# A change to a kernel

A Trainium2 kernel in raw Bass. Each change is traced through the code before it is run; then its result is given, and at the end why.

## The inputs

From the reference program:

~~~python
D_MODEL = 1024
BATCH = 1
SEQ = 256
DEPTH = 2
M_HEADS = 4
M_HEAD_DIM = 128
M_WIDTH = M_HEADS * M_HEAD_DIM
M_CONV = 4
M_CHUNK = 128
M_INIT = -1e30
ROPE_DIM = 64
ROPE_THETA = 10000.0
S_HEADS = 8
S_HEAD_DIM = ROPE_DIM
S_WIDTH = S_HEADS * S_HEAD_DIM
S_KV_RANK = 256
IDX_HEADS = 4
IDX_DIM = ROPE_DIM
IDX_TOPK_MAX = 256
S_QBLOCK = 64
DA_HEADS = 4
DA_HEAD_DIM = ROPE_DIM
DA_V_DIM = 2 * DA_HEAD_DIM
DA_WIDTH = DA_HEADS * DA_V_DIM
DA_QBLOCK = 128
N_BRANCH = 3
BRANCH_WIDTH = 512
FF_DIM = ((8 * D_MODEL + 3 * 256 - 1) // (3 * 256)) * 256
EPS = 1e-6
_SEG_SIZES = (
    2 * M_WIDTH,
    M_WIDTH,
    M_WIDTH,
    2 * M_HEADS,
    S_WIDTH,
    S_KV_RANK,
    IDX_HEADS * IDX_DIM,
    IDX_DIM,
    IDX_HEADS,
    2 * DA_HEADS * DA_HEAD_DIM,
    2 * DA_HEADS * DA_HEAD_DIM,
    DA_WIDTH,
    N_BRANCH * D_MODEL,
)
IN_COLS = sum(_SEG_SIZES)
RET_HEADS = 4
RET_QK_DIM = D_MODEL // RET_HEADS
RET_V_DIM = 2 * RET_QK_DIM
RET_V_TOTAL = RET_HEADS * RET_V_DIM
def setup_inputs(seed=0):
    out = dict(first_inputs(seed))
    for name, value in second_inputs(seed + 1).items():
        if name != "x":
            out[name + "_2"] = value
    return out
def setup_inputs(seed=0):
    import zlib
    import numpy as np
    out = dict(_drawn_inputs(seed))
    spreads = {}
    factors = {'b_gate': 2.691,
     'dsa_kv_norm_g': 3.349,
     'dsa_q_norm_g': 3.19,
     'dsa_k_norm_g': 8.0,
     'norm_ffn0_2': 3.4,
     'norm_final_2': 22.844,
     'norm_mix0_2': 4.488,
     'norm_mix1_2': 8.0,
     'norm_ffn1_2': 64.0}
    for name, (base, spread) in spreads.items():
        noise = np.random.default_rng([zlib.crc32(name.encode()), seed]).standard_normal(out[name].shape)
        drawn = base * np.exp(spread * noise) if base else spread * noise
        out[name] = __import__('jax').numpy.asarray(drawn.astype(out[name].dtype))
    for name, factor in factors.items():
        out[name] = (out[name] * factor).astype(out[name].dtype)
    return out
~~~

## The kernel

This version passes the check below. Parts that the changes do not touch are left out, as marked.

~~~python
import math
from contextlib import ExitStack
import numpy as np
import concourse.bass as bass
from concourse import mybir
F32 = mybir.dt.float32
F32R = mybir.dt.float32r
I32 = mybir.dt.int32
ALU = mybir.AluOpType
ACT = mybir.ActivationFunctionType
AX = mybir.AxisListType
P = 128
D = 1024
KT = D // P
SEQ = 256
TT = SEQ // P
DEPTH = 2
HALF = 512
# ... lines 19 to 35 left out
RING = 6
# ... lines 37 to 66 left out
class Signal:
    def __init__(self, name, sem):
        self.name, self.sem = name, sem
        self.marked, self.seen = 0, {}
    def tick(self, n=1):
        self.marked += n
        return n
class Engine:
    def __init__(self, eng, name, points):
        self.eng, self.name = eng, name
# ... lines 77 to 80 left out
    def latest(self, sig):
        return sig.marked
# ... lines 83 to 85 left out
def build(nc, a, out, token_rows, expert_rows):
    ctx = ExitStack()
    with ctx:
        def sb(name, shape, dt=F32):
            return ctx.enter_context(nc.sbuf_tensor(name, shape, dt))
        def signal(name):
            return Signal(name, ctx.enter_context(nc.semaphore(name)))
# ... lines 93 to 100 left out
        with ExitStack() as room:
            ring_low = room.enter_context(nc.sbuf_tensor("ring_low", [P, RING, UNIT], F32R))
# ... lines 103 to 114 left out
        tmp = sb("tmp", [P, 4, HALF])
# ... lines 116 to 148 left out
        with ExitStack() as mixers:
            def mx(name, shape):
                return mixers.enter_context(nc.sbuf_tensor(name, shape, F32))
# ... lines 152 to 163 left out
        with ExitStack() as ffns:
            def fx(name, shape, dt=F32R):
                return ffns.enter_context(nc.sbuf_tensor(name, shape, dt))
            parts = fx("parts", [P, 2, KT + 4, SEQ])
# ... lines 168 to 172 left out
        def hidden(i, late):
            return late_hidden[i] if late else parts[:, i, KT:KT + 4, :]
        def overlay(name, skip, shape, dt=F32):
            with ExitStack() as room:
                if skip:
                    room.enter_context(nc.sbuf_tensor(name + "_skip", [P, skip // 4], F32))
                return room.enter_context(nc.sbuf_tensor(name, shape, dt))
# ... lines 180 to 208 left out
        rope_cos = tmp[:, 2, :].rearrange("p (a t d) -> p a t d", a=4, t=TT)
        rope_sin = tmp[:, 3, :].rearrange("p (a t d) -> p a t d", a=4, t=TT)
        bank = [ctx.enter_context(nc.psum_tensor(f"bank{i}", [P, HALF], F32)) for i in range(8)]
# ... lines 212 to 233 left out
        params = signal("params_loaded")
        bias_high = signal("gate_bias_high")
        bias_made = signal("gate_bias_parts")
        stored = signal("stored")
        used = signal("weights_used")
        for_act = signal("bank_for_act")
        for_dve = signal("bank_for_dve")
        act_freed = signal("act_emptied")
        dve_freed = signal("dve_emptied")
        high_act = signal("weights_high")
        half_high = signal("half_unit_high")
        half_low = signal("half_unit_low")
        low_made = signal("weights_low")
        column_high = signal("column_unit_high")
        column_low = signal("column_unit_low")
        mix_high_made = signal("mixer_inputs_high")
        gate_in_low = signal("gate_inputs_low")
        head_sums = signal("head_squares_summed")
        rope_tables = signal("rope_tables_with_gains")
# ... lines 253 to 255 left out
        dve_step = signal("dve_step")
# ... lines 257 to 310 left out
        def place(n, shape):
            k, c = shape
            return ring[:, n % RING, 0:k * c].rearrange("p (k c) -> p k c", k=k)
        def place_split(m, shape):
            k, c = shape
# ... lines 316 to 328 left out
        def column_place(unit, k=1, width=UNIT):
            chunk, i = unit
            p = high_places[COLUMNS[chunk].split()[i]]
            if len(p.shape) == 2:
# ... lines 333 to 357 left out
        def _(eng):
            pe = Engine(eng, "pe", points)
            issued = [0]
            n_split = [0]
# ... lines 362 to 366 left out
            last_bank = [None]
            half_added = [0, 0]
            open_banks = set()
            place_free, place_read, place_taken, column_unit = {}, {}, [], {}
            low_in = [None]
            def take(shape):
                n = issued[0]
                issued[0] += 1
                eng.wait_ge(loaded[n % RING].sem, 16 * (n // RING + 1))
                return place(n, shape)
            def take_split(shape):
                issued[0] += 1
                n_split[0] += 1
                unit_of_split.append(issued[0] - 1)
                unit_read.append((low_made, n_split[0]))
                eng.wait_ge(low_made.sem, n_split[0])
                return place_split(n_split[0] - 1, shape)
            def new_stage():
                half_free.extend(split_read[max(m for m in range(n_split[0]) if split_place(m) == half_place(h) // 2)]
                                 for h in range(n_half[0], n_half[0] + HALVES))
            def take_half(j, by_column):
                if j == 0:
                    issued[0] += 1
                h = n_half[0]
                n_half[0] += 1
                unit_of_half.append((issued[0] - 1, j, by_column))
                if len(half_free) <= h:
                    half_free.append(half_read[h - HALVES])
                if j == 1:
                    unit_read.append((half_low, h + 1))
                eng.wait_ge(half_low.sem, h + 1)
                return place_half(h, by_column)
            def take_column(shape, chunk):
# ... lines 400 to 403 left out
                column_free.append(place_read.get(name, []) + place_free.pop(name, []))
                k, width = shape
                unit_of_column.append((n, shape, (chunk, i)))
                place_taken.append(name)
                eng.wait_ge(column_low.sem, len(unit_of_column))
                low = ring_low[:, n % RING, 0:k * width].rearrange("p (t c) -> p t c", t=TT)
                return [v.rearrange("p t (k c) -> p t k c", c=width) for v in (column_place((chunk, i), k, width), low)]
            def row(w, k):
                return w[:, k // w.shape[2], k % w.shape[2], :]
            def half_done(ins=None, sig=None):
                if ins is not None:
                    ins.then_inc(used.sem, used.tick())
                half_read.append((sig or used, (sig or used).marked))
# ... lines 417 to 427 left out
            def hand(ins, b, who):
                sig, banks = (for_act, act_banks) if who == "act" else (for_dve, dve_banks)
                ins.then_inc(sig.sem, sig.tick())
                banks.append(b)
                last[b] = [(act_freed if who == "act" else dve_freed, sig.marked)]
# ... lines 433 to 435 left out
            def mm(o, l, r, first, final, **kw):
                return nc.tensor.matmul(o, l, r, start=first, stop=final, **kw)
            def point(name):
                points.setdefault(name, []).append(
                    {act_freed.name: for_act.marked, dve_freed.name: for_dve.marked})
            def read(ins, units):
                if ins is not None:
                    ins.then_inc(used.sem, used.tick())
                    unit_read.extend([(used, used.marked)] * units)
            def read_by(sig, units):
                unit_read.extend([(sig, sig.marked)] * units)
            def columns_done(sig, units):
                read_by(sig, units)
                for _ in range(units):
                    place_read[place_taken.pop(0)] = [(sig, sig.marked)]
            def split_done(sig, units):
                split_read.extend([(sig, sig.marked)] * units)
            def mm3(o, l, r, first, final):
                mm(o, l(0), r(0), first, False)
                mm(o, l(0), r(1), False, False)
                return mm(o, l(1), r(0), False, final)
            def transposes(src_of, n_src, who, pool=ALL, rows=P):
                b = fill(pool)
                for i in range(n_src):
                    ins = nc.tensor.transpose(bank[b][:, i * P:i * P + rows], src_of(i), ident[0:rows, 0:rows])
                hand(ins, b, who)
                last_bank[0] = b
            def filler(products, pool):
                if products:
                    b = fill(pool)
                    for _ in range(products):
                        mm(bank[b][:, :], ident, const[:, 0:HALF], True, True)
# ... lines 468 to 485 left out
            def tile_row(tt):
                eng.wait_ge(tile_rstd.sem, pe.next(tile_rstd))
                for g in range(2):
                    b = fill(ALL)
                    hand(mm(bank[b][:, 0:P], xsum[:, 3, tt:tt + 1].broadcast_to([P, P]), ident, True, True), b, "dve")
# ... lines 491 to 493 left out
            def give_low(b):
                last[b].append((x_low, x_low.marked + x_low.tick()))
                low_banks.append(b)
# ... lines 497 to 501 left out
            def turn_residual(h, pool=None):
                eng.wait_ge(dve_freed.sem, half_added[h])
                turn_input(x, (2 * h, 2 * h + 1), pool or (HIGH if h else ALL))
                if h == 0:
                    inputs_at[0] = x_low.marked - 1
            def input_ready(k):
                if inputs_at[0] and k % 2 == 0:
                    eng.wait_ge(x_low.sem, inputs_at[0] + k // 2)
                if k == KT - 1:
                    inputs_at[0] = 0
            def feature_split(who):
                b = fill(ALL)
                for f in range(2):
                    w = take_half(f, True)
                    for k in range(KT):
                        input_ready(k)
                        ins = mm3(bank[b][:, f * SEQ:(f + 1) * SEQ], lambda i: w[i][:, k, :],
# ... lines 519 to 523 left out
            def feature_split_first(who):
# ... lines 525 to 527 left out
                for first in (0, KT // 2):
                    for f in range(2):
                        if first == 0:
                            w.append(take_half(f, True))
                        for k in range(first, first + KT // 2):
                            input_ready(k)
                            ins = mm3(bank[b[f]][:, f * SEQ:(f + 1) * SEQ], lambda i: w[f][i][:, k, :],
# ... lines 535 to 541 left out
            def chunk_split(who, after_first=None):
                b = [fill(ALL) for _ in range(TT)]
                open_banks.update(b)
                for k2 in range(KT // 2):
                    w = [v.rearrange("p (k c) -> p k c", k=2) for v in take_half(k2 % 2, False)]
                    ins = []
                    for tt in range(TT):
                        for k in (2 * k2, 2 * k2 + 1):
                            input_ready(k)
                            ins.append(mm3(bank[b[tt]][:, :], lambda i: xparts[:, i, k, tt * P:(tt + 1) * P],
# ... lines 552 to 554 left out
                    if k2 == 0 and after_first is not None:
# ... lines 556 to 560 left out
            def token_row(r):
                b = fill(ALL)
                for tt in range(TT):
                    ins = mm(bank[b][:, tt * P:(tt + 1) * P], xsum[:, r, tt:tt + 1].broadcast_to([P, P]), ident, True, True)
                hand(ins, b, "dve")
            def to_x_split(lhs, ntile, ready, name="out"):
                bs = [fill(ALL) for _ in range(4)]
                def product(k, w, h, tt):
                    return mm3(bank[bs[2 * h + tt]][:, :], lambda i: lhs(i, k, tt),
# ... lines 570 to 578 left out
                for h in range(2):
# ... lines 580 to 589 left out
                    half_added[h] = for_dve.marked
# ... lines 591 to 600 left out
            def chunk_tiles(n, bias=None):
                views = [take((4, n)), take((4, n))]
                for tt in range(TT):
                    b = fill(ALL)
                    if bias is not None:
                        mm(bank[b][:, 0:n], bias_row[:, bias:bias + 1].broadcast_to([P, P]), bias_parts[:, 0:n], True, False)
                    for k in range(KT):
                        ins = mm(bank[b][:, 0:n], xn_tile(k, tt), views[k // 4][:, k % 4, :],
                                 k == 0 and bias is None, k == KT - 1)
# ... lines 610 to 618 left out
            def split_chunk(n, chunk, bias=None, by_tile=()):
                b = [fill(ALL) for _ in range(TT)]
                open_banks.update(b)
                for u in range(2):
                    if bias is not None and u == 0:
                        for tt in range(TT):
                            mm(bank[b[tt]][:, 0:n], bias_row[:, bias:bias + 1].broadcast_to([P, P]), bias_parts[:, 0:n],
# ... lines 626 to 628 left out
                    for tt in range(TT):
                        c = slice(tt * P, (tt + 1) * P)
                        for k in range(4 * u, 4 * u + 4):
                            ins.append(mm3(bank[b[tt]][:, 0:n], lambda i: mix_part(i, k)[:, c], lambda i: row(w[i], k % 4),
                                           k == 0 and bias is None, k == KT - 1))
# ... lines 634 to 648 left out
            def split_feature_major(who):
                w = [take_column((4, 512), "qk") for _ in range(2)]
                for fp in range(2):
                    b = fill(ALL)
                    for f in range(2):
                        for k in range(KT):
                            c = (2 * fp + f) * P
                            ins = mm3(bank[b][:, f * SEQ:(f + 1) * SEQ], lambda i: row(w[k // 4][i], k % 4)[:, c:c + P],
# ... lines 657 to 660 left out
            def feature_major(who, first):
# ... lines 662 to 664 left out
                for tt in (1, 0):
                    for fp in range(2):
                        if tt == 1:
                            views.append(take((KT, 256)))
                        for f in range(2):
                            c = f * P
                            o = bank[b[fp]][:, f * SEQ + tt * P:f * SEQ + (tt + 1) * P]
                            for k in range(KT):
                                if (fp, f) == (0, 0) and k % 4 == 0:
                                    eng.wait_ge(dve_freed.sem, pe.point("xnT half", dve_freed))
                                ins = mm(o, views[fp][:, k, c:c + P], xn_tile(k, tt), k == 0, k == KT - 1)
# ... lines 676 to 681 left out
                            point("qk")
                open_banks.difference_update(b)
                read_by(for_act if who == "act" else for_dve, 2)
            def tiles(body, big):
                if big is None:
                    body(1)
                else:
                    with eng.If(big):
                        body(1)
                return body(0)
            def gate_or_up(n, who, big=None, between=None, after_unit=None):
                b = [fill(LOW), fill(LOW)]
                shape = (4, 512) if n == 512 else (8, 256)
                for first in range(0, KT, shape[0]):
                    w = take_split(shape)
                    def body(tt):
                        c = slice(tt * P, (tt + 1) * P)
                        ins = []
                        for k in range(first, first + shape[0]):
                            input_ready(k)
                            ins.append(mm3(bank[b[tt]][:, 0:n], lambda i: parts[:, i, k, c],
                                           lambda i: w[i][:, k - first, :], k == 0, k == KT - 1))
                        return ins
                    if big is not None and inputs_at[0]:
                        eng.wait_ge(x_low.sem, inputs_at[0] + (first + shape[0]) // 2 - 1)
                        if first + shape[0] == KT:
                            inputs_at[0] = 0
                    if between is not None and first == 0:
                        body(1)
                        between()
                        ins = body(0)
                    else:
                        ins = tiles(body, big)
                    if first + shape[0] < KT:
                        ins[-1].then_inc(used.sem, used.tick())
                        split_done(used, 1)
                        if after_unit is not None:
                            after_unit()
                hand(ins[0], b[1], who)
                hand(ins[-1], b[0], who)
                split_done(for_act if who == "act" else for_dve, 1)
                point("gate" if who == "act" else "up")
            def turn_hidden(n, big=None, pool=LOW):
                eng.wait_ge(dve_freed.sem, pe.point("up", dve_freed))
                b = [fill(pool), fill(pool)]
                def body(tt):
                    return [nc.tensor.transpose(bank[b[tt]][:, f * P:(f + 1) * P],
                                                hb[:, tt, f * P:(f + 1) * P], ident) for f in range(n // P)]
                ins = tiles(body, big)
# ... lines 731 to 733 left out
                for tt in (1, 0):
                    last[b[tt]].append((hidden_low, hidden_low.marked + hidden_low.tick()))
                    low_banks.append(b[tt])
            def turn_first(n, big=None):
                turn_hidden(n, big, HIGH)
                hidden_at[0] = hidden_low.marked
            def down_split(n, first, ends, big=None, units=(0, 1)):
                eng.wait_ge(hidden_low.sem, hidden_at[0])
                for u in units[:n // 256]:
                    w = take_split((2, 1024))
                    def body(tt):
                        c = slice(tt * P, (tt + 1) * P)
                        return [mm3(bank[4 + 2 * tt + h][:, :], lambda i: hidden(i, ends)[:, f, c],
                                    lambda i: w[i][:, f % 2, h * HALF:(h + 1) * HALF],
                                    first and f == 0, ends and f == n // P - 1)
                                for f in (2 * u, 2 * u + 1) for h in range(2)]
                    ins = tiles(body, big)
                    if not ends or u < n // 256 - 1:
                        ins[-1].then_inc(used.sem, used.tick())
                        split_done(used, 1)
                if ends and n // 256 - 1 in units:
                    who = "dve" if big is None else "act"
                    for i, b in ((0, 6), (1, 7), (2, 4), (3, 5)):
                        hand(ins[i], b, who)
                        if big is None:
                            point("x")
                    split_done(for_dve if big is None else for_act, 1)
            def down_halves(big):
                eng.wait_ge(hidden_low.sem, hidden_at[0])
                w = []
                for h in range(2):
                    for u in range(2):
                        if h == 0:
                            w.append(take_split((2, 1024)))
                        def body(tt):
                            c = slice(tt * P, (tt + 1) * P)
                            return [mm3(bank[4 + 2 * tt + h][:, :], lambda i: hidden(i, True)[:, f, c],
                                        lambda i: w[u][i][:, f % 2, h * HALF:(h + 1) * HALF], False, f == 3)
                                    for f in (2 * u, 2 * u + 1)]
                        ins = tiles(body, big)
                    hand(ins[0], 6 + h, "act")
                    hand(ins[1], 4 + h, "act")
                    point("last y")
                split_done(for_act, 2)
            def before_last(n, n_last, big=None):
                down_split(n, False, False, big, units=(0,))
                turn_hidden(n_last, big)
                down_split(n, False, False, big, units=(1,))
                hidden_at[0] = hidden_low.marked
            def down_by_half(units):
                w = []
                for h in range(2):
                    for j, (n, u, ends) in enumerate(units):
                        if h == 0:
                            if ends:
                                eng.wait_ge(hidden_low.sem, hidden_low.marked)
                            w.append(take_split((2, 1024)))
                        if (h, j) == (1, 1):
                            turn_residual(0, LOW)
                        for tt in range(TT):
                            for f in (2 * u, 2 * u + 1):
                                ins = mm3(bank[4 + 2 * tt + h][:, :], lambda i: hidden(i, ends)[:, f, tt * P:(tt + 1) * P],
                                          lambda i: w[j][i][:, f % 2, h * HALF:(h + 1) * HALF],
                                          False, ends and f == n // P - 1)
# ... lines 798 to 803 left out
                    half_added[h] = for_dve.marked
                split_done(for_dve, 1)
            def down_by_tile(units):
                w = []
                for tt in (1, 0):
                    for j, (n, u, ends) in enumerate(units):
                        if tt == 1:
                            if ends:
                                eng.wait_ge(hidden_low.sem, hidden_low.marked)
                            w.append(take_split((2, 1024)))
                        for f in (2 * u, 2 * u + 1):
                            if (tt, j, f) == (0, 1, 2 * u + 1):
                                turn_tile(1, LOW)
                            ins = [mm3(bank[4 + 2 * tt + h][:, :], lambda i: hidden(i, ends)[:, f, tt * P:(tt + 1) * P],
                                       lambda i: w[j][i][:, f % 2, h * HALF:(h + 1) * HALF],
                                       False, ends and f == n // P - 1) for h in range(2)]
# ... lines 820 to 827 left out
            def ffn(groups, by_half):
                for i, (_, n) in enumerate(groups):
                    if i > 1:
                        turn_hidden(groups[i - 1][1])
                        hidden_at[0] = hidden_low.marked
# ... lines 833 to 849 left out
            def layer(li):
# ... lines 851 to 875 left out
                kv_ready = x_low.marked
# ... lines 877 to 883 left out
                for g in range(2):
                    for tt in range(TT):
                        c = g * SEQ + tt * P
                        ins = mm(bank[b][0:4, c:c + P], zc(tt, C_IF + 4 * g, 4), ident, True, True)
# ... lines 888 to 890 left out
                for tt in range(TT):
                    for odd in range(2):
# ... lines 893 to 895 left out
                        for i in range(2):
                            ins = mm(bank[b][:, i * n:(i + 1) * n], iqT[q, i, tt * P:(tt + 1) * P], ikT[q, 0:n],
# ... lines 898 to 905 left out
                def head_scores(which):
                    eng.wait_ge(act_freed.sem, pe.point("heads", act_freed))
                    for j in range(6):
# ... lines 909 to 911 left out
                        for i, h in enumerate(hs):
                            ins = mm(bank[b][:, i * ns:(i + 1) * ns], hT4[q, which, h // 2, tt * P:(tt + 1) * P],
                                     hT4[q, which + 1, h // 2, 0:ns], True, True)
                        hand(ins, b, "dve")
                def turn_branch(parts=False):
                    for half in range(2):
                        transposes(lambda i: yb[:, i % 2, (2 * half + i // 2) * P:(2 * half + i // 2 + 1) * P], 4,
                                   "act")
                        if parts:
# ... lines 921 to 926 left out
                def split_branch(br, ahead_of_last=None):
                    eng.wait_ge(act_freed.sem, pe.point("branch", act_freed))
                    eng.wait_ge(x_low.sem, x_low.marked)
                    w = [take_column((2, 1024), f"b{br}") for _ in range(2)]
                    for h in range(2):
                        for tt in range(TT):
                            if ahead_of_last is not None and (h, tt) == (1, 1):
                                ahead_of_last()
                            b = fill(ALL)
                            for k in range(4):
                                ins = mm3(bank[b][:, :], lambda i: y_parts[br][i][:, k, tt * P:(tt + 1) * P],
# ... lines 938 to 944 left out
                for tt in range(TT):
                    for h in range(2):
                        b = fill(ALL)
                        for k in range(2):
                            ins = mm3(bank[b][:, :], lambda i: kv_parts[:, i, k, tt * P:(tt + 1) * P],
# ... lines 950 to 957 left out
                place_free["E"] = [(for_act, for_act.marked)]
# ... lines 959 to 962 left out
                place_free["H"] = [(for_dve, for_dve.marked)]
# ... lines 964 to 974 left out
                for j in range(6):
# ... lines 976 to 983 left out
                    for i, h in enumerate(hs):
                        for s in range(tt + 1):
                            c = (i * (tt + 1) + s) * P
                            ins = mm(bank[bo][:, h * HD:(h + 1) * HD], pT[:, j % 2, c:c + P],
# ... lines 988 to 997 left out
                place_free["D"] = [(for_act, for_act.marked)]
# ... lines 999 to 1005 left out
                place_free["G"] = [(for_dve, for_dve.marked)]
# ... lines 1007 to 1017 left out
                half_free.append((for_act, for_act.marked))
                eng.wait_ge(act_freed.sem, pe.point("dv", act_freed))
                for n, (tt, jj) in enumerate(steps):
# ... lines 1021 to 1025 left out
                    for i in range(4):
                        h = i if tt == 0 else 2 * jj + i // 2
                        s = 0 if tt == 0 else i % 2
                        ins = mm(bank[bo][:, h * P:(h + 1) * P], pT[:, (tt + jj) % 2, i * P:(i + 1) * P],
# ... lines 1030 to 1033 left out
                place_free["B"] = [(for_dve, for_dve.marked)]
# ... lines 1035 to 1038 left out
                half_free.append((for_dve, for_dve.marked))
                split_branch(2, lambda: turn_merged(0))
                half_free.append((mrg_dve, 2 * li + 2))
                merged_at = x_low.marked - 1
                def merged_ready(k):
                    if k == 1:
                        turn_merged(1)
                        half_free.append((for_act, for_act.marked))
# ... lines 1047 to 1050 left out
            def mlstm_weights(between):
# ... lines 1052 to 1061 left out
                def exponents(h):
                    b = fill(ALL)
                    hand(mm(bank[b][:, 0:SEQ], ident[0:4, h:h + 1].broadcast_to([4, P]), rowf[:, ROW_MAX, :], True, True), b, "dve")
                    point("exponents")
                exponents(0)
                for h in range(4):
# ... lines 1068 to 1070 left out
                    for o, s, t0, n in ((0, 0, 0, SEQ), (SEQ, 1, P, P)):
                        ins = mm(bank[b][:, o:o + n], mqkT[:, 4 + h, s * P:(s + 1) * P], mqkT[:, h, t0:t0 + n],
# ... lines 1073 to 1077 left out
            def mlstm_values():
                eng.wait_ge(act_freed.sem, pe.point("v", act_freed))
                for h in range(4):
                    eng.wait_ge(dve_freed.sem, pe.point("weights", dve_freed))
                    b = fill(ALL)
                    mm(bank[b][:, 0:129], pbuf[:, h, 0:P], v_ext[:, 0, h, :], True, True)
                    mm(bank[b][:, 129:258], pbuf[:, h, P:SEQ], v_ext[:, 0, h, :], True, False)
# ... lines 1085 to 1228 left out
            def combine(big, h):
# ... lines 1230 to 1234 left out
                with eng.If(big):
                    for out in outs:
                        product(1, out, first=True, final=False)
                        product(0, out, first=False, final=True).then_inc(for_dve.sem, 1)
# ... lines 1239 to 1242 left out
            big = tokens(0) > P
# ... lines 1244 to 1246 left out
            for e in range(NE):
# ... lines 1248 to 1262 left out
                if e + 1 < NE:
                    big = tokens(e + 1) > P
# ... lines 1265 to 1276 left out
        def _(eng):
# ... lines 1278 to 1358 left out
            def expert_high(units, first=dense_splits):
                for _ in range(units):
# ... lines 1361 to 1366 left out
                    A(split[:, split_place(m), 0, :], ring[:, n % RING, :],
                      ACT.Copy).then_inc(high_act.sem, high_act.tick())
# ... lines 1369 to 1712 left out
        def _(eng):
# ... lines 1714 to 1728 left out
            def mean_squares(o, i, n):
                V.tensor_scalar(o, i, 1.0 / n, EPS, ALU.mult, ALU.add).then_inc(mean_sq.sem, mean_sq.tick())
# ... lines 1731 to 1812 left out
            def token_lows(pairs):
                for kp in pairs:
# ... lines 1815 to 1817 left out
                    high, low = (parts[:, i, 2 * kp:2 * kp + 2, :].rearrange("p k t -> p (k t)") for i in range(2))
                    V.tensor_tensor(low, b[:, :], high.bitcast(F32), ALU.subtract).then_inc(x_low.sem, 1)
            def weights_low(units):
                for _ in range(units):
                    n, m = unit_of_split[nth_split[0]], nth_split[0]
                    nth_split[0] += 1
                    eng.wait_ge(high_act.sem, m + 1)
                    V.tensor_tensor(split[:, split_place(m), 1, :], ring[:, n % RING, :],
                                    split[:, split_place(m), 0, :].bitcast(F32),
                                    ALU.subtract).then_inc(low_made.sem, low_made.tick())
            nth_half = [0]
            def half_lows(count):
                for _ in range(count):
# ... lines 1831 to 1833 left out
                    high, low = place_half(h, by_column)
# ... lines 1835 to 1844 left out
            def turned_low(kp):
# ... lines 1846 to 1848 left out
                high, low = (merged_parts[i][:, 2 * kp:2 * kp + 2, :].rearrange("p f t -> p (f t)") for i in range(2))
                V.tensor_tensor(low, b[:, :], high.bitcast(F32), ALU.subtract).then_inc(x_low.sem, 1)
# ... lines 1851 to 1875 left out
            def hidden_lows(n, late):
                eng.wait_ge(act_freed.sem, dve.point("turned", act_freed))
                for tt in (1, 0):
                    b = bank[low_banks[nth_low[0]]]
                    nth_low[0] += 1
                    high, low = (hidden(i, late)[:, 0:n // P, tt * P:(tt + 1) * P] for i in range(2))
# ... lines 1882 to 1949 left out
            def setup():
# ... lines 1951 to 1963 left out
                V.tensor_reduce(lam[:, 0, :], prod, AX.X, ALU.add).then_inc(lam_dve.sem, lam_dve.tick())
                eng.wait_ge(lam_dve.sem, dve.latest(lam_dve))
            def setup_end():
                eng.wait_ge(bias_high.sem, dve.next(bias_high))
                low = bias_parts[32:32 + DEPTH * 6, :]
# ... lines 1969 to 1999 left out
            def column_lows(*units):
                for unit in units:
# ... lines 2002 to 2006 left out
                    low, whole = (r[:, n % RING, 0:k * width].rearrange("p (t c) -> p t c", t=TT) for r in (ring_low, ring))
                    V.tensor_tensor(low, whole, column_place(named, k, width).bitcast(F32),
                                    ALU.subtract).then_inc(column_low.sem, column_low.tick())
            def mix_low(tt):
                eng.wait_ge(mix_high_made.sem, dve.next(mix_high_made))
                c = slice(tt * P, (tt + 1) * P)
                low, whole = (r[:, :, c].rearrange("p (i k) t -> p i k t", i=2) for r in (xs_low, xnT))
# ... lines 2014 to 2118 left out
            def layer(li):
# ... lines 2120 to 2177 left out
                eng.wait_ge(rope_tables.sem, dve.next(rope_tables))
# ... lines 2179 to 2211 left out
                def merge(br, first):
                    eng.wait_ge(act_freed.sem, dve.point("gates", act_freed))
                    for h in range(2):
                        for tt in range(TT):
# ... lines 2216 to 2224 left out
                            else:
                                t = tmp[:, 2 * (tt % 2) + h, :]
                                emptied(V.tensor_tensor(t, b[:, :], g, ALU.mult))
                                ins = V.tensor_tensor(m, m, t, ALU.add)
# ... lines 2229 to 2232 left out
                def branch_lows(br, gain=None):
                    for half in range(2):
# ... lines 2235 to 2237 left out
                        high, low = y_parts[br]
                        if gain is None:
                            high, low = (y[:, 2 * half:2 * half + 2, :].rearrange("p f t -> p (f t)") for y in (high, low))
                            ins = V.tensor_tensor(low, b[:, :], high.bitcast(F32), ALU.subtract)
                        else:
                            for j in range(2):
                                f = 2 * half + j
                                ins = V.scalar_tensor_tensor(low[:, f, :], b[:, j * SEQ:(j + 1) * SEQ], gain(f),
                                                             high[:, f, :].bitcast(F32), ALU.mult, ALU.subtract)
# ... lines 2247 to 2261 left out
                for n in range(8):
# ... lines 2263 to 2270 left out
                    ins = V.scalar_tensor_tensor(p, p, psum_row[:, 1, c:c + 1], t, ALU.mult, ALU.add)
# ... lines 2272 to 2310 left out
            for i in range(8):
# ... lines 2312 to 2323 left out
                V.tensor_tensor(o[:, f + 1, :], u[2], u[3], ALU.add).then_inc(ret_dve.sem, ret_dve.tick())
# ... lines 2325 to 2370 left out
            for c in range(4):
# ... lines 2372 to 2382 left out
                for f in (2 * c, 2 * c + 1):
                    w = [gcol[:, G_CW2 + j * KT + f:G_CW2 + j * KT + f + 1] for j in range(3)]
                    then(V.tensor_scalar(cC[:, f, :], cu[:, f, :], w[2], None, ALU.mult))
                    for j in (1, 0):
                        o = cC[:, f, 2 - j:SEQ]
                        then(V.scalar_tensor_tensor(o, cu[:, f, 0:SEQ - 2 + j], w[j], o, ALU.mult, ALU.add))
# ... lines 2389 to 2422 left out
            then(V.tensor_tensor(c0, c0, c1, ALU.add))
            then(V.tensor_reduce(r[R_RANK], c0, AX.X, ALU.add))
# ... lines 2425 to 2429 left out
            then(V.tensor_scalar(unchosen, r[R_MASK], -1000.0, 1000.0, ALU.mult, ALU.add))
# ... lines 2431 to 2433 left out
            emptied(V.tensor_tensor(route[:, 0, :, 0:NE], b[:, 0:16].rearrange("p (t e) -> p t e", t=TT), unchosen,
                                    ALU.add))
# ... lines 2436 to 2441 left out
            def row_numbers():
                position, row_of_slot = (const[:, c:c + NE * TT].rearrange("p (e s) -> p e s", e=NE) for c in (K_POS, K_ROW))
                then(V.tensor_tensor(beyond[:, 1, :, :], position, beyond[:, 0, :, :], ALU.is_ge))
                V.scalar_tensor_tensor(filled[:, :, :], beyond[:, 1, :, :], float(UNFILLED), row_of_slot, ALU.mult,
                                       ALU.add).then_inc(filled_dve.sem, filled_dve.tick())
                first_of = rt[:, 8, 0, :]
                then(V.tensor_scalar(first_of, iota[:, 0:NE], float(SEQ), None, ALU.mult))
                then(V.tensor_tensor(r[9], route[:, 0, :, 0:NE], first_of.unsqueeze(1).broadcast_to([P, TT, NE]),
                                     ALU.add))
                row = rt[:, 11, 0, 0:4]
                for i, m in enumerate((R_M0, R_M1)):
                    then(V.tensor_tensor(r[R_TMP], r[m], r[9], ALU.mult))
                    then(V.tensor_reduce(row[:, 2 * i:2 * i + 2], r[R_TMP], AX.X, ALU.add))
# ... lines 2455 to 2461 left out
            for i, m in enumerate((R_M0, R_M1)):
                then(V.tensor_tensor(r[R_TMP], r[m], r[R_LOGIT], ALU.mult))
                then(V.tensor_reduce(rt2[:, i, :], r[R_TMP], AX.X, ALU.add))
# ... lines 2465 to 2471 left out
            def gate_values():
                eng.wait_ge(exp2_act.sem, dve.next(exp2_act))
                then(V.tensor_scalar(rt2[:, 4, :], rt2[:, 3, :], 1.0, None, ALU.add))
# ... lines 2475 to 2478 left out
                then(V.tensor_tensor(route[:, 1, :, 0:NE], r[R_GATE], r[R_TMP], ALU.add))
# ... lines 2480 to 2487 left out
        def _(eng):
# ... lines 2489 to 2492 left out
                        for k in (K_C2, K_S2))
            H = HD // 2
            eng.wait_ge(tables_loaded.sem, 16 * TABLE_LOADS)
            eng.wait_ge(params.sem, 16 * PARAMS)
            for li in range(DEPTH):
                eng.wait_ge(xs_dve.sem, pool.next(xs_dve, TT))
                gain = qk_gain[:, :, li, :].unsqueeze(2).broadcast_to([P, 4, TT, HD])
                nc.gpsimd.tensor_tensor(rope_sin[:, :, :, 0:H], sin[:, :, :, 0:H], gain[:, :, :, H:HD], ALU.mult)
                nc.gpsimd.tensor_tensor(rope_sin[:, :, :, H:HD], sin[:, :, :, H:HD], gain[:, :, :, 0:H], ALU.mult)
                nc.gpsimd.tensor_tensor(rope_cos, cos, gain, ALU.mult).then_inc(rope_tables.sem, rope_tables.tick())
            for _ in range(RH):
                eng.wait_ge(dve_freed.sem, pool.point("ret_w", dve_freed))
            nc.gpsimd.memset(zeros, 0.0).then_inc(zeros_made.sem, zeros_made.tick())
            eng.wait_ge(zeros_made.sem, pool.next(zeros_made))
            for i in range(2 * NE):
                eng.dma_start(token_rows[i * P:(i + 1) * P, :], zeros).then_inc(zero_stored.sem, zero_stored.tick(16))
                eng.wait_ge(zero_stored.sem, pool.next(zero_stored, 16))
            for i in range(2 * (NE - 1)):
                eng.dma_start(expert_rows[i * P:(i + 1) * P, :], zeros).then_inc(zero_stored.sem, zero_stored.tick(16))
                eng.wait_ge(zero_stored.sem, pool.next(zero_stored, 16))
# ... lines 2513 to 2541 left out
            final = len(unit_read) - 1
            eng.wait_ge(loaded[final % RING].sem, 16 * (final // RING + 1))
# ... lines 2544 to 2549 left out
        def _(eng):
# ... lines 2551 to 2554 left out
            def parameters():
# ... lines 2556 to 2561 left out
                assert params.marked == 16 * PARAMS
# ... lines 2563 to 2568 left out
            def stream(src, shape):
# ... lines 2570 to 2573 left out
                dst = ring[:, n % RING, :] if shape == (1, UNIT) else place(n, shape)
# ... lines 2575 to 2668 left out
    for tt in range(TT):
# ... lines 2670 to 2701 left out
def kernel(**inputs):
# ... lines 2703 to 2717 left out
    aps = {name: nc.dram_tensor("in_" + name, v.shape, mybir.dt.from_np(v.dtype), kind="ExternalInput").ap()
# ... lines 2719 to 2725 left out
~~~

## The check

Each version is built for the chip and then run in the instruction-level simulator with its race detector on. The run must end, and the outputs must be finite and agree with the reference within bounds. A version can fail by a data race, a semaphore race, a deadlock, NaN or inf, wrong values, a read of memory that it has not written, or a refusal by the build. The simulator fills memory that was never written with NaN and refuses most reads of bytes that still belong to an earlier tile.

## Change 1, to the kernel above

~~~diff
--- before.py
+++ after.py
@@ -240,6 +240,7 @@
         for_dve = signal("bank_for_dve")
         act_freed = signal("act_emptied")
         dve_freed = signal("dve_emptied")
+        acc_sem = signal("accumulated")
         high_act = signal("weights_high")
         half_high = signal("half_unit_high")
         half_low = signal("half_unit_low")
@@ -2500,6 +2501,10 @@
                 nc.gpsimd.tensor_tensor(rope_sin[:, :, :, 0:H], sin[:, :, :, 0:H], gain[:, :, :, H:HD], ALU.mult)
                 nc.gpsimd.tensor_tensor(rope_sin[:, :, :, H:HD], sin[:, :, :, H:HD], gain[:, :, :, 0:H], ALU.mult)
                 nc.gpsimd.tensor_tensor(rope_cos, cos, gain, ALU.mult).then_inc(rope_tables.sem, rope_tables.tick())
+                if li == 0:
+                    eng.wait_ge(rope_tables.sem, rope_tables.marked)
+                    eng.dma_start(rope_cos, rope_sin, accum_op=ALU.add).then_inc(acc_sem.sem, 16)
+                    eng.wait_ge(acc_sem.sem, 16)
             for _ in range(RH):
                 eng.wait_ge(dve_freed.sem, pool.point("ret_w", dve_freed))
             nc.gpsimd.memset(zeros, 0.0).then_inc(zeros_made.sem, zeros_made.tick())
~~~

### Trace

1. The hunks, in order.
 - Hunk 1 adds `acc_sem = signal("accumulated")`, one more hardware semaphore. No buffer or shape changes.
 - Hunk 2, in the GpSimd block's `for li in range(DEPTH)` loop and only at `li == 0`, adds a wait on `rope_tables`, an accumulating DMA with destination `rope_cos` and source `rope_sin`, and a wait on `acc_sem` for 16. It touches `tmp[:, 2, :]` and `tmp[:, 3, :]`.

2. Hunk 1: does the new semaphore fit, and is it used alone? The Trainium skill gives 256 semaphores per NeuronCore. The printed code shows a few dozen signals, with more in left-out lines, so no total can be formed, but one more is small growth. Only the new DMA increments `acc_sem`, by 16, and only the next line waits on it, with the literal 16. The guard `li == 0` lets this run once, so the value goes from 0 to 16 and the wait is exact. Leaving `acc_sem.marked` at 0 does no harm, because no printed line calls `next` or `latest` on it.

3. Hunk 2, operands. `rope_cos = tmp[:, 2, :].rearrange("p (a t d) -> p a t d", a=4, t=TT)`. `tmp` is `[P, 4, HALF]` in F32, so the slice holds 512 elements per partition. With a=4 and t=2, d is 64, giving `[128, 4, 2, 64]`. `rope_sin` has the same shape at `tmp[:, 3, :]`. The two ranges are disjoint, 2048 bytes each per partition. Both sides are F32, so there is no cast. The issuing engine is GpSimd, and the Trainium skill's page on DMA ties accumulation during DMA to that path. No destination element is named twice. Nothing printed makes the build refuse it.

4. Hunk 2, first wait. At `li = 0`, the line `nc.gpsimd.tensor_tensor(rope_cos, cos, gain, ALU.mult).then_inc(rope_tables.sem, rope_tables.tick())` raises `marked` from 0 to 1. The new line therefore waits for `rope_tables >= 1`, met by that instruction's completion. Is `rope_sin` finished as well? Its two halves are written by the two preceding instructions on the same engine, and each core works through its share in order, with completion taken over all eight cores. The last instruction's completion therefore follows all shares of the earlier two. The DMA's source and destination are ready when it issues. Nothing here waits in a cycle: Pool waits on its own earlier instruction, then on its own DMA.

5. Who else uses `rope_cos` at this point? The vector engine's `layer(li)` has `eng.wait_ge(rope_tables.sem, dve.next(rope_tables))`. For layer 0 that is a wait for 1, the very value set in step 4. Pool's wait and the vector engine's wait are released by the same increment, before the DMA is issued. The exact table reads after that wait are in left-out lines; the wait's only evident purpose is to protect reads of `rope_cos` and `rope_sin`, the only buffers this semaphore publishes.

6. Could something hold the vector engine until the DMA lands? The DMA's completion is signalled only through `acc_sem`. Its only waiter is the Pool line that follows. Pool's next increment of `rope_tables` comes at `li = 1`, after `eng.wait_ge(xs_dve.sem, pool.next(xs_dve, TT))`, which is a signal the vector engine must give for layer 1 and so lies beyond its layer 0 work. The layer 0 reads of `rope_cos` therefore cannot depend on the DMA's end. The DMA reads the destination and writes it about 2 µs later, while the vector engine reads the same 2048 bytes per partition. The accesses are unordered on every schedule.

7. The remaining places. `tmp` rows 2 and 3 are also scratch: `t = tmp[:, 2 * (tt % 2) + h, :]` in `merge` writes row 2 at `(h, tt) = (0, 1)` and row 3 at `(1, 1)`. These too have no printed order against the DMA's write and read, although they come later in the layer.
 At `li = 1` the guard skips the DMA. Pool has waited for it by then, so its own rewrite of the tables is ordered.

8. Values, if the race were absent: the cosine table would become cos·gain plus the signed sine·gain, so layer 0's rotation of the heads would be wrong. The numbers stay finite.

9. Weighing: the missing edge between the accumulating DMA into `rope_cos` and the vector engine's reads released by `rope_tables >= 1` holds on every schedule, and the detector meets it in layer 0, before any output comparison. The wrong table is a second fault, seen only at the end. The forecast is a data race.

Verdict before the run: it fails with a data race (chance of passing: 2 in 100).

### Result

The version failed with a data race.

~~~text
RaceCondition: Single-core race (core 0)
READ(tmp) without proper synchronization with prior op WRITE(tmp) that updates accumulated to 16, but this READ only waited on accumulated >= 0. The prior op is SDMA packets on SWDGE queue 0 (qPoolDynamic) engines 0,1,2,3,4,5,6,7,8,9,10,11,12,13,14,15 (#0 on engine 0).
Prior Instruction I-26986 :  PL DMACopy wait:S[rope_tables_with_gains]>=1 out=[dt.float32@tmp_set+1024:[[2048, 128], [1, 512]]] in=[dt.float32@tmp_set+1536:[[2048, 128], [1, 512]]] queue=qPoolDynamic mode=Copy oob_is_err=True cce_op=AluOpType.add single_packet=False ant_dge_precooked=False  update:S[accumulated]+=16
Current Instruction I-23557 : DVE TensorTensor wait:S[dve_step]>=44 out=[dt.float32@tmp_set:[[2048, 128], [1, 512]]] in=[dt.float32@tmp_set:[[2048, 128], [1, 512]], dt.float32@tmp_set+1024:[[2048, 128], [0, 8], [1, 64]]] op=AluOpType.mult  update:S[dve_step]++1
~~~

## Trying a fix

Steps 5 and 6 found this fault: I-26986 is the new DMA, writing `rope_cos` at `tmp_set+1024`; I-23557 is the DVE read released with `accumulated >= 0`. The wrong table of step 8 stands behind it. `rope_tables` must follow an accumulation that yields cos·gain.

~~~diff
--- before.py
+++ after.py
@@ -242,4 +242,5 @@
         dve_freed = signal("dve_emptied")
         acc_sem = signal("accumulated")
+        cos_made = signal("cosine_product_made")
         high_act = signal("weights_high")
         half_high = signal("half_unit_high")
@@ -2499,11 +2500,15 @@
                 eng.wait_ge(xs_dve.sem, pool.next(xs_dve, TT))
                 gain = qk_gain[:, :, li, :].unsqueeze(2).broadcast_to([P, 4, TT, HD])
-                nc.gpsimd.tensor_tensor(rope_sin[:, :, :, 0:H], sin[:, :, :, 0:H], gain[:, :, :, H:HD], ALU.mult)
-                nc.gpsimd.tensor_tensor(rope_sin[:, :, :, H:HD], sin[:, :, :, H:HD], gain[:, :, :, 0:H], ALU.mult)
-                nc.gpsimd.tensor_tensor(rope_cos, cos, gain, ALU.mult).then_inc(rope_tables.sem, rope_tables.tick())
                 if li == 0:
-                    eng.wait_ge(rope_tables.sem, rope_tables.marked)
+                    nc.gpsimd.memset(tmp[:, 2, :], 0.0)
+                    nc.gpsimd.tensor_tensor(rope_sin, cos, gain, ALU.mult).then_inc(cos_made.sem, cos_made.tick())
+                    eng.wait_ge(cos_made.sem, cos_made.marked)
                     eng.dma_start(rope_cos, rope_sin, accum_op=ALU.add).then_inc(acc_sem.sem, 16)
                     eng.wait_ge(acc_sem.sem, 16)
+                nc.gpsimd.tensor_tensor(rope_sin[:, :, :, 0:H], sin[:, :, :, 0:H], gain[:, :, :, H:HD], ALU.mult)
+                ins = nc.gpsimd.tensor_tensor(rope_sin[:, :, :, H:HD], sin[:, :, :, H:HD], gain[:, :, :, 0:H], ALU.mult)
+                if li > 0:
+                    ins = nc.gpsimd.tensor_tensor(rope_cos, cos, gain, ALU.mult)
+                ins.then_inc(rope_tables.sem, rope_tables.tick())
             for _ in range(RH):
                 eng.wait_ge(dve_freed.sem, pool.point("ret_w", dve_freed))
~~~

In layer 0 the DMA adds cos·gain, held in `rope_sin`, onto zeros. Pool waits for all 16, writes the sines and only then raises `rope_tables`, so the reader follows the DMA and the values are exact. Each layer still gives one tick. The risks are one more semaphore and the unsignalled memset before the DMA, ordered only by the Pool product behind it, as the sine halves were. Both look small. Chance of passing: 88 in 100.

The patched version passed the check.

The pass confirms that layer 0's reads now follow the DMA, and that the table it builds keeps the outputs within bounds; the patched version was not run on a chip. The patch cures the fault. It gives up the overlap of the DMA with layer 0's first table reads, and the sum of cosine and sine: the DMA now adds the cosine product onto zeros. Reordering and new values were not tested apart.

## Why change 1 failed

The deciding rule is from the Trainium skill's DMA page: written data is safe only once the full completion increment has arrived. Before the change no DMA wrote the table in the printed Pool loop; the instruction that increments `rope_tables` was its last writer, so one wait protected each layer's reads. A chip could be harmed too (not run): engines and DMA are unsynchronized, so the read may meet old or new table values.

The trace in hindsight. The forecast was right. Steps 5 and 6 decided it. Step 6's "about 2 µs later" is unsupported: about 2 µs is a DMA's fixed cost, mostly its completion, not the gap between its read of the destination and its write. Step 5 rested on left-out lines for the actual table reads; the message settles this with a vector multiply that reads the table. Step 6's claim that the vector engine gives layer 1's `xs_dve` after its layer 0 work also rests on lines left out; the message confirms the missing edge. Step 7's scratch conflicts with `merge` were not reported. Step 8's second fault, a table holding cosine plus sine, was not run to a comparison; the patched version does not have it, since its DMA adds the cosine product onto zeros and the sines are written afterwards.

To carry over. When a DMA rewrites a buffer after a semaphore has already published it, check that each later reader is ordered after the DMA's full completion, by its own wait or, as in the patch, by a signal raised after such a wait; a wait by the issuing engine alone does not hold back readers released by the earlier increment.
